# A change to a kernel

A Trainium2 kernel in Tile. Each change is traced through the code before it is run; then its result is given, and at the end why.

## The inputs

From the reference program:

~~~python
D_MODEL = 1024
BATCH = 1
SEQ = 512
DEPTH = 2
BLOCK = 128
NORM_EPS = 1e-6
SWA_WINDOW = 128
SWA_HEADS = 4
SWA_KV_HEADS = 2
SWA_HEAD_DIM = 64
CONV_WIDTH = 256
CONV_K = 3
MLA_HEADS = 4
MLA_Q_RANK = 256
MLA_KV_RANK = 128
MLA_NOPE_DIM = 64
MLA_ROPE_DIM = 32
MLA_V_DIM = 64
ROPE_THETA = 10000.0
SB_HEADS = 4
SB_HEAD_DIM = 64
GROUP_WIDTH = 256
N_GROUPS = 4
D_MIX = GROUP_WIDTH * N_GROUPS
A_Q = SWA_HEADS * SWA_HEAD_DIM
A_KV = SWA_KV_HEADS * SWA_HEAD_DIM
SB_W = SB_HEADS * SB_HEAD_DIM
IN_SIZES = (A_Q, A_KV, A_KV,
            CONV_WIDTH, CONV_WIDTH, CONV_WIDTH,
            MLA_Q_RANK, MLA_KV_RANK, MLA_ROPE_DIM,
            SB_W, SB_W, SB_W,
            D_MIX)
D_IN = int(sum(IN_SIZES))
SPLIT_IDX = [int(v) for v in np.cumsum(IN_SIZES)[:-1]]
GRID_W = 64
CTX_LEN = 256
HEAD_DIM = 64
ATTN_W = D_MODEL // 2
N_Q_HEADS = ATTN_W // HEAD_DIM
N_KV_HEADS = max(1, N_Q_HEADS // 4)
GQA_GROUP = N_Q_HEADS // N_KV_HEADS
KV_W = N_KV_HEADS * HEAD_DIM
Q0 = 0
def setup_inputs(seed=0):
    out = dict(first_inputs(seed))
    for name, value in second_inputs(seed + 1).items():
        if name != "x":
            out[name + "_2"] = value
    return out
def setup_inputs(seed=0):
    import zlib
    import numpy as np
    out = dict(_drawn_inputs(seed))
    spreads = {}
    factors = {'attn_sinks': 5.289,
     'conv_b': 8.0,
     'mla_q_norm': 5.051,
     'mla_kv_norm': 3.468,
     'ctx_2': 3.787,
     'g_pre_mix_2': 4.657,
     'g_post_mix_2': 4.634,
     'g_pre_ffn_2': 3.259,
     'g_post_ffn_2': 4.749,
     'g_q_2': 8.0,
     'g_k_2': 8.0,
     'b_hy_conv_2': 8.0,
     'hy_b1_2': 8.0,
     'hy_fr1_2': 8.0,
     'hy_b2_2': 7.226,
     'hy_fr2_2': 8.0,
     'b_ffn_conv_2': 8.0}
    for name, (base, spread) in spreads.items():
        noise = np.random.default_rng([zlib.crc32(name.encode()), seed]).standard_normal(out[name].shape)
        drawn = base * np.exp(spread * noise) if base else spread * noise
        out[name] = jnp.asarray(drawn.astype(out[name].dtype))
    for name, factor in factors.items():
        out[name] = (out[name] * factor).astype(out[name].dtype)
    return out
~~~

## The kernel

This version passes the check below. Parts that the changes do not touch are left out, as marked.

~~~python
import math
import numpy as np
import concourse.bass as bass
import concourse.tile as tile
from concourse import mybir
F32 = mybir.dt.float32
F32R = mybir.dt.float32r
I32 = mybir.dt.int32
AF = mybir.ActivationFunctionType
ALU = mybir.AluOpType
AX = mybir.AxisListType
PSUM = bass.MemoryType.PSUM
P = 128
D = 1024
KD = D // P
S = 512
NT = S // P
C = 256
DEPTH = 2
EPS = 1e-6
NEG = -1e30
# ... lines 22 to 36 left out
M1_DQ0, M1_AQ, M1_BB, M1_BC, M1_BX, M1_G = 0, 4, 7, 9, 11, 13
# ... lines 38 to 48 left out
def constants():
# ... lines 50 to 56 left out
    swa = np.where((diff >= 0) & (diff < 128), 0.0, NEG).astype(f)
# ... lines 58 to 76 left out
def dft_tables():
    out = {}
    f = np.float32
    for tag, n in (("x", S), ("c", C)):
        nt = n // P
# ... lines 82 to 84 left out
        cos, sin = np.cos(ang), -np.sin(ang)
# ... lines 86 to 116 left out
    sin = np.concatenate([-np.sin(r), np.sin(r), -np.sin(c), np.sin(c)], axis=1)
# ... lines 118 to 120 left out
def pack2(g, a):
# ... lines 122 to 126 left out
    bias, gain = np.zeros((DEPTH, 6, 4, 32, 256), f), np.ones((DEPTH, 6, 4, 32, 256), f)
# ... lines 128 to 172 left out
def pack(inp):
# ... lines 174 to 177 left out
    two = range(DEPTH)
# ... lines 179 to 181 left out
    a["b1_wv"] = np.stack([tiles_b(w[l][:, np.concatenate([_r(A_V, 128), _r(D_V, 256)])], 2) for l in two])
    a["b1_uq"] = np.stack([tiles_b(g["mla_w_uq"][l], 2)[0] for l in two])
    a["b1_ukv"] = np.ascontiguousarray(g["mla_w_ukv"])
    a["b1_wo"] = np.ascontiguousarray(g["w_out"].reshape(DEPTH, KD, P, D))
# ... lines 186 to 201 left out
    a["b1_sink"] = np.ascontiguousarray(g["attn_sinks"])
    a["cst"], _ = constants()
# ... lines 204 to 209 stand in the diff
        self.n = 0
        self.const = ctx.enter_context(tc.tile_pool(name="const", bufs=1))
# ... lines 212 to 218 left out
    def name(self, s):
        self.n += 1
        return f"{s}_{self.n}"
    def small(self, n, tag="s", dt=F32):
        return self.sm.tile([P, n], dt, tag=f"{tag}{n}", name=self.name("s"))
    def setup(self):
# ... lines 225 to 231 left out
        for n, (a, b) in off.items():
            setattr(self, "swa1" if n == "swa" else n, self.cst[:, a : a + b])
        self.swa_mask = (self.swa0, self.swa1)
        self.ones = c.tile([P, P], F32, tag="ones", name="ones")
# ... lines 236 to 242 stand in the diff
        for e in earlier:
            self.tc.add_manual_dep(
                ins.ins,
                e.ins.name,
                mybir.DependencyInfo(mybir.DependencyClass.NoSync, mybir.DependencyReason.DATA),
                reason="tables",
            )
    def split(self, src, h, l, scale=1.0):
        nc = self.nc
        if isinstance(scale, float) and scale == 1.0:
            nc.scalar.activation(h, src, AF.Copy)
            nc.vector.tensor_tensor(l, src, h.bitcast(F32), op=ALU.subtract)
        else:
            nc.scalar.activation(h, src, AF.Copy, scale=scale)
            nc.vector.scalar_tensor_tensor(l, src, scale, h.bitcast(F32), op0=ALU.mult, op1=ALU.subtract)
    def wload(self, src, n, q=None):
        nc = self.nc
        raw = self.wp.tile([P, 1024], F32, tag="raw", name=self.name("raw"), bufs=self.nraw)
        h = self.wp.tile([P, 1024], F32R, tag="wh", name=self.name("wh"))
        l = self.wp.tile([P, 1024], F32R, tag="wl", name=self.name("wl"))
        (q or nc.sync).dma_start(raw[:, :n], src)
        self.split(raw[:, :n], h[:, :n], l[:, :n])
        return h, l
    def mm3(self, out, lhsT, rhs, start, stop):
        nc = self.nc
        (ah, al), (bh, bl) = lhsT, rhs
        nc.tensor.matmul(out, lhsT=ah, rhs=bh, start=start, stop=False)
        nc.tensor.matmul(out, lhsT=ah, rhs=bl, start=False, stop=False)
        nc.tensor.matmul(out, lhsT=al, rhs=bh, start=False, stop=stop)
# ... lines 272 to 281 left out
    def norm_t(self, x, nt, xn, h, l, scale, shift=None):
# ... lines 283 to 298 left out
    def rope_tables(self):
# ... lines 300 to 315 left out
        self.sin = c.tile([P, NT, half], F32, tag="sin", name="sin")
        self.nsin = c.tile([P, NT, half], F32, tag="nsin", name="nsin")
        nc.scalar.activation(self.sin, a, AF.Sin)
        nc.vector.tensor_scalar(self.nsin, self.sin, -1.0, None, op0=ALU.mult)
        nc.vector.scalar_tensor_tensor(k, a, -1.0, a, op0=ALU.mult, op1=ALU.max)
        nc.vector.tensor_scalar(k, k, -1.0, math.pi / 2, op0=ALU.mult, op1=ALU.add)
        nc.scalar.activation(self.cos2[:, :, :half], k, AF.Sin)
        nc.vector.tensor_copy(self.cos2[:, :, half:], self.cos2[:, :, :half])
    def reduce_angle(self, a, k, steps):
        nc = self.nc
        c1 = 6.28125
        c2 = float(np.float32(math.floor((TWO_PI - c1) * 2**21) / 2**21))
        c3 = float(np.float32(TWO_PI - c1 - c2))
        big = 12582912.0
        for s in steps:
            u = 2.0**s
            nc.vector.tensor_scalar(k, a, 1.0 / (TWO_PI * u), big, op0=ALU.mult, op1=ALU.add)
            nc.vector.tensor_scalar(k, k, big, None, op0=ALU.subtract)
            for cc in (c1, c2, c3):
                nc.vector.scalar_tensor_tensor(a, k, -cc * u, a, op0=ALU.mult, op1=ALU.add)
        lim = 3.1415925
        nc.vector.tensor_scalar(a, a, lim, -lim, op0=ALU.min, op1=ALU.max)
    def block1(self):
        tc = self.tc
        with (
            tc.tile_pool(name="b1", bufs=1) as pool,
            tc.tile_pool(name="b1big", bufs=3) as big,
            tc.tile_pool(name="b1w", bufs=6) as wk,
            tc.tile_pool(name="b1p", bufs=1) as pp,
            tc.tile_pool(name="pm", bufs=2, space=PSUM) as pm,
            tc.tile_pool(name="pa", bufs=2, space=PSUM) as pa,
            tc.tile_pool(name="py", bufs=2, space=PSUM) as py,
            tc.tile_pool(name="pt", bufs=2, space=PSUM) as pt,
        ):
# ... lines 350 to 372 stand in the diff
        return pool.tile([P, 512], F32, tag=tag, name=self.name(tag))
    def mtile(self, l, u):
        w = self.wload(self.d["b1_wa"][l, u], 1024)
        ps = self.pm.tile([P, 512], F32, tag="pm", name=self.name("pm"))
        for k in range(KD):
            ks = slice(k * P, k * P + P)
            self.mm3(ps, (w[0][:, ks], w[1][:, ks]), (self.hT[0][:, k, :], self.hT[1][:, k, :]), k == 0, k == KD - 1)
# ... lines 380 to 386 stand in the diff
        g_pre, self.cw, self.cb, self.g_grp = (vec[:, a:b] for a, b in ((0, 8), (8, 14), (14, 16), (16, 24)))
        self.sink = self.pool.tile([P, 4], F32, tag="sink", name=self.name("sink"), bufs=2)
        nc.scalar.dma_start(self.sink, d["b1_sink"][l : l + 1, :].to_broadcast((P, 4)))
        gpost = self.pool.tile([P, D], F32, tag="gpost", name=self.name("gpost"))
        nc.scalar.dma_start(gpost, d["b1_row"][l : l + 1, :].to_broadcast((P, D)))
        self.gc = self.pool.tile([P, 384], F32, tag="gc", name=self.name("gc"))
        nc.scalar.dma_start(self.gc, d["b1_gc"][l : l + 1, :].to_broadcast((P, 384)))
        self.hT = [self.big.tile([P, KD, S], F32R, tag="big", name=self.name("hT")) for _ in range(2)]
# ... lines 395 to 435 stand in the diff
        nc.sync.dma_start(wq, d["b1_uq"][l])
# ... lines 437 to 439 left out
        pc = self.four_banks()
        for kk in range(4):
            w = self.wload(d["b1_wc"][l, kk], 832)
            for t in range(NT):
                ts = slice(t * P, t * P + P)
                for j in range(2):
# ... lines 446 to 451 stand in the diff
            for a, n in ((0, 256), (256, 128)):
                r = self.rstd(self.square_sum(pc[t][:, a : a + n], ck[:, a : a + n]), 1, n)
                nc.vector.scalar_tensor_tensor(ck[:, a : a + n], pc[t][:, a : a + n], r, self.gc[:, a : a + n], op0=ALU.mult, op1=ALU.mult)
            nc.scalar.activation(kr[:, t, :], pc[t][:, 384:416], AF.Copy)
            pt = self.bank(self.pt, "pt")
            for f in range(3):
                nc.tensor.transpose(pt[:, f * P : f * P + P], ck[:, f * P : f * P + P], self.ident)
            ts = slice(t * P, t * P + P)
            self.copy(cT[:, :, ts], pt[:, :384].rearrange("p (f e) -> p f e", f=3))
        krr = self.pool.tile([P, NT, 32], F32, tag="krr", name=self.name("krr"))
        tmp = self.pool.tile([P, NT, 32], F32, tag="krt", name=self.name("krt"))
        self.rope(krr, kr, tmp, self.cos2, self.sin, self.nsin)
        self.qT = self.pool.tile([P, 4, S], F32, tag="qT", name=self.name("qT"))
        self.kT = self.pool.tile([P, 4, S], F32, tag="kT", name=self.name("kT"))
        self.vc = self.pool.tile([P, NT, 4, 64], F32, tag="vc", name=self.name("vc"))
        for t in range(NT):
            ts = slice(t * P, t * P + P)
            pq = self.bank(self.pa, "pa")
            for k in range(2):
                ws = slice(k * 384, k * 384 + 384)
                nc.tensor.matmul(pq[:, :384], lhsT=cT[:, k, ts], rhs=wq[:, ws], start=k == 0, stop=k == 1)
            q = pq[:, :384].rearrange("p (h e) -> p h e", h=4)
            qs = self.wtile("qs").rearrange("p (h e) -> p h e", h=4)
            nc.scalar.activation(qs[:, :, :64], q[:, :, :64], AF.Copy)
            cos = self.cos2[:, t, :].unsqueeze(1).to_broadcast([P, 4, 32])
            sin = self.sin[:, t, :].unsqueeze(1).to_broadcast([P, 4, 16])
            nsin = self.nsin[:, t, :].unsqueeze(1).to_broadcast([P, 4, 16])
            self.rope(qs[:, :, 64:96], q[:, :, 64:96], qs[:, :, 96:128], cos, sin, nsin)
            pk = self.bank(self.pa, "pa")
            nc.tensor.matmul(pk, lhsT=cT[:, 2, ts], rhs=wkv, start=True, stop=True)
            kv = pk.rearrange("p (h e) -> p h e", h=4)
            ks = self.wtile("ks").rearrange("p (h e) -> p h e", h=4)
            nc.scalar.activation(ks[:, :, :64], kv[:, :, :64], AF.Copy)
            nc.vector.tensor_copy(ks[:, :, 64:96], krr[:, t, :].unsqueeze(1).to_broadcast([P, 4, 32]))
            nc.scalar.activation(self.vc[:, t], kv[:, :, 64:], AF.Copy)
            for src, dst in ((qs, self.qT), (ks, self.kT)):
                pt = self.bank(self.pt, "pt")
                for h in range(4):
                    nc.tensor.transpose(pt[:96, h * P : h * P + P], src[:, h, :96], self.ident)
                o, i = dst[:96, :, ts], pt[:96].rearrange("p (h e) -> p h e", h=4)
                if src is qs:
# ... lines 493 to 498 stand in the diff
        nc = self.nc
        nc.vector.tensor_tensor(out, x, cos, op=ALU.mult)
        nc.vector.tensor_tensor(tmp[:, :, :16], x[:, :, 16:], nsin, op=ALU.mult)
        nc.vector.tensor_tensor(tmp[:, :, 16:], x[:, :, :16], sin, op=ALU.mult)
        nc.vector.tensor_tensor(out, out, tmp, op=ALU.add)
# ... lines 504 to 537 stand in the diff
        self.lns, self.tanhs = [], []
        ys = []
        for pr in range(2):
            y = self.bank(self.py, "py")
            nc.tensor.matmul(y, lhsT=self.zb[:, :P], rhs=self.zb, start=True, stop=False, skip_group_check=True)
# ... lines 543 to 548 stand in the diff
                    z = self.pa.tile([P, 512], F32, tag="pa", name=self.name("z"))[:, :n]
                    nc.tensor.matmul(z, lhsT=qk[rows, 2 * pr + 1, kt * P : kt * P + P], rhs=qk[rows, 2 * pr, kt * P :], start=True, stop=False, skip_group_check=True)
                    t = self.pp.tile([P, n], F32, tag=f"sp{kt}", name=self.name("sp"), bufs=2)
                    nc.scalar.activation(t, z, AF.Abs)
                    nc.scalar.activation(t, t, AF.Exp, scale=-1.0)
                    ln = nc.scalar.activation(t, t, AF.Ln, bias=1.0)
                    self.after(ln, [load])
                    self.lns.append(ln)
                    nc.vector.scalar_tensor_tensor(t, z, 0.0, t, op0=ALU.max, op1=ALU.add)
                    nc.gpsimd.affine_select(out=t[:, :P], in_=t[:, :P], pattern=[[1, P]], compare_op=ALU.is_gt, fill=0.0, base=0, channel_multiplier=-1)
                    sp[hh, kt] = t
                    nc.tensor.matmul(z, lhsT=self.ntri, rhs=t, start=False, stop=kt == NT - 1, skip_group_check=True)
                    for k2 in range(kt + 1, NT):
                        nc.tensor.matmul(z[:, (k2 - kt) * P :], lhsT=self.none, rhs=sp[hh, k2], start=False, stop=k2 == NT - 1, skip_group_check=True)
                    a = self.pp.tile([P, 512], F32, tag="sa", name=self.name("sa"), bufs=2)[:, :n]
                    nc.scalar.activation(a, z, AF.Exp)
                    nc.gpsimd.affine_select(out=a[:, :P], in_=a[:, :P], pattern=[[1, P]], compare_op=ALU.is_gt, fill=0.0, base=0, channel_multiplier=-1)
                    att[hh] = a
# ... lines 567 to 581 stand in the diff
                for i in range(NT):
                    n = (i + 1) * P
                    s = self.pa.tile([P, 512], F32, tag="pa", name=self.name("s"))[:, :n]
                    nc.tensor.matmul(s, lhsT=self.qT[:96, h, i * P : i * P + P], rhs=self.kT[:96, h, :n], start=True, stop=True)
                    p = self.pp.tile([P, n], F32, tag=f"pr{i}", name=self.name("p"))
                    self.softmax(p, s, self.causal[:, 512 - n :], scale)
                    ps_.append(p)
                for kts in ((0,), (1, 3), (2,)):
                    pt = self.pt.tile([P, 512], F32, tag="pt", name=self.name("pt"))
                    at = 0
                    for kt in kts:
                        for i in range(kt, NT):
                            nc.tensor.transpose(pt[:, at : at + P], ps_[i][:, kt * P : kt * P + P], self.ident)
                            at += P
# ... lines 596 to 607 stand in the diff
            self.nc.scalar.activation(out, in_, AF.Copy)
        else:
            self.nc.vector.tensor_copy(out, in_)
    def softmax(self, p, s, mask, scale):
        nc = self.nc
        m = self.small(1, "m")
        nc.vector.tensor_tensor_reduce(p, s, mask, 1.0, -3e38, op0=ALU.add, op1=ALU.max, accum_out=m)
        nc.vector.tensor_scalar(m, m, -scale, None, op0=ALU.mult)
        z = self.small(1, "z")
        nc.scalar.activation(p, p, AF.Exp, scale=scale, bias=m, accum_out=z)
        r = self.small(1, "zr")
        nc.vector.reciprocal(r, z)
        nc.vector.tensor_scalar(p, p, r, None, op0=ALU.mult)
    def swa(self, l, qk):
# ... lines 622 to 627 stand in the diff
            z = self.small(4, "z")
            p = self.pp.tile([P, 4, 256], F32, tag="swp", name=self.name("swp"))
            for h in range(4):
                g, j = h // 2, h % 2
                rows = slice(64 * g, 64 * g + 64)
                s = self.bank(self.pa, "pa")[:, :256]
                nc.tensor.matmul(s, lhsT=qk[rows, j, i * P : i * P + P], rhs=qk[rows, 2, w0 : w0 + 256], start=True, stop=True)
                nc.vector.tensor_tensor_reduce(p[:, h], s, mask, 1.0, -3e38, op0=ALU.add, op1=ALU.max, accum_out=m[:, h : h + 1])
# ... lines 636 to 641 left out
            for h in range(4):
                nc.scalar.activation(p[:, h], p[:, h], AF.Exp, scale=0.125, bias=nm[:, h : h + 1], accum_out=z[:, h : h + 1])
            nc.vector.tensor_tensor(z, z, es, op=ALU.add)
# ... lines 645 to 648 left out
            for b in range(nb):
                pt = self.bank(self.pt, "pt")
                for h in range(4):
                    nc.tensor.transpose(pt[:, h * P : h * P + P], p[:, h, b * P : b * P + P], self.ident)
                pT = self.wtile("swt").rearrange("p (h e) -> p h e", h=4)
                self.copy(pT, pt.rearrange("p (h e) -> p h e", h=4))
                kt = max(0, i - 1) + b
# ... lines 656 to 669 stand in the diff
            nc.vector.tensor_tensor(u[:, 2:], px, c, op=ALU.mult)
            y = self.wtile("cy")
# ... lines 672 to 680 stand in the diff
        y2 = self.wtile("y2")
        nc.scalar.activation(y2, y, AF.Square)
        zz = self.z[:, f, :]
        nc.vector.scalar_tensor_tensor(zz, y, self.g_grp[:, f : f + 1], zz, op0=ALU.mult, op1=ALU.mult)
        pt = self.bank(self.pt, "pt")
        for t in range(NT):
            ts = slice(t * P, t * P + P)
            nc.tensor.matmul(pt[:, ts], lhsT=y2[:, ts], rhs=self.ones, start=True, stop=True)
        s, q = self.ssq[:, g], pt.rearrange("p (t e) -> p t e", t=NT)[:, :, 0]
        if j == 0:
            nc.vector.tensor_copy(s, q)
        else:
            nc.vector.tensor_tensor(s, q, s, op=ALU.add)
    def group_scale(self, g):
        nc = self.nc
        r = self.rstd(self.ssq[:, g], 4, 256)
        dg = self.wtile("dg")
        pt = self.bank(self.pt, "pt")
        for t in range(NT):
            ts = slice(t * P, t * P + P)
            nc.vector.tensor_scalar(dg[:, ts], self.ident, r[:, t : t + 1], 0.5, op0=ALU.mult, op1=ALU.mult)
            nc.tensor.matmul(pt[:, ts], lhsT=self.ones, rhs=dg[:, ts], start=True, stop=True)
        for j in range(2):
# ... lines 704 to 725 stand in the diff
        s = self.small(2, "q")
        for c in range(2):
            cs = slice(c * 512, c * 512 + 512)
            nc.scalar.activation(tmp[:, cs], banks[c], AF.Square, accum_out=s[:, c : c + 1])
        q = self.small(1, "q")
        nc.vector.tensor_tensor(q, s[:, 0:1], s[:, 1:2], op=ALU.add)
        r = self.rstd(q, 1, D)
        for c in range(2):
            cs = slice(c * 512, c * 512 + 512)
            nc.vector.scalar_tensor_tensor(tmp[:, cs], banks[c], r, gain[:, cs], op0=ALU.mult, op1=ALU.mult)
# ... lines 736 to 746 stand in the diff
            zt = self.pp.tile([33, 512], F32, tag="pr3", name=self.name("hyz"))
            nc.scalar.dma_start(zt[:, :n], d["hyz_" + tag])
# ... lines 749 to 751 left out
            for j, (k0, k) in enumerate(((0, 33), (64, 64))):
                ps = self.bank(self.pt, "pt")[:64, :n]
                nc.tensor.matmul(ps, lhsT=w[:k, k0 : k0 + 64], rhs=a[:k], start=True, stop=True)
                ak = self.pp.tile([P, 1280], F32, tag="pT", name=self.name("ak"), bufs=2)
# ... lines 756 to 762 stand in the diff
                ps = self.bank(self.pa, "pa")
                nc.tensor.matmul(ps, lhsT=a[:, t * P : t * P + P], rhs=w[:, 128:640], start=True, stop=True)
                nc.vector.tensor_tensor(fb[:, t], ps, dec[:, t], op=ALU.mult)
            nc.scalar.activation(ab[:, :nt], fb[:, :nt], AF.Abs)
            ps = self.bank(self.pt, "pt")
            for t in range(nt):
                nc.tensor.matmul(ps, lhsT=self.ones, rhs=ab[:, t], start=t == 0, stop=t == nt - 1)
            r = self.wtile("r")
            nc.scalar.activation(r[:, :256], ps[:, :256], AF.Copy)
            nc.vector.tensor_tensor(r[:, :256], ps[:, 256:], r[:, :256], op=ALU.add)
            nc.vector.reciprocal(r[:, :256], r[:, :256])
            rb = r[:, :256].unsqueeze(1).to_broadcast([P, nt, 256])
            for o, op in ((0, ALU.add), (256, ALU.subtract)):
# ... lines 776 to 778 left out
            sd = self.dram(f"sd_{l}{tag}", (P, nt, 512))
            nc.sync.dma_start(sd, ab[:, :nt])
            self.sd[l, tag] = sd
    def spectra(self, l, tag):
        nc = self.nc
        n = S if tag == "x" else C
        nt = n // P
        raw = self.pool.tile([P, 4, 512], F32, tag="sbqk", name=self.name("sdr"))
        nc.sync.dma_start(raw[:, :nt], self.sd[l, tag])
        h = self.pool.tile([P, 4, 512], F32R, tag="qT", name=self.name("sdh"))
        lo = self.pool.tile([P, 4, 512], F32R, tag="kT", name=self.name("sdl"))
        self.split(raw[:, :nt], h[:, :nt], lo[:, :nt])
        kd = self.dram(f"kd_{l}{tag}", (nt, P, 768))
        for ft in range(nt):
            wh, wl = (w[:, : nt * 256].rearrange("p (k r f) -> p k r f", k=nt, r=2) for w in self.wload(self.d["fwd_" + tag][ft], nt * 256))
            ps = self.bank(self.pm, "pm")
            for r in range(2):
                rs = slice(256 * r, 256 * r + 256)
                for k in range(nt):
                    self.mm3(ps[:, rs], (wh[:, k, r], wl[:, k, r]), (h[:, k, rs], lo[:, k, rs]), k == 0, k == nt - 1)
            o = self.wtile("kd")
            self.copy(o, ps)
# ... lines 801 to 803 left out
    def fourier_weights(self, l):
        nc = self.nc
        bd = self.pool.tile([P, 2, 2, 256], F32, tag="gpost", name=self.name("bd"))
        nc.scalar.dma_start(bd, self.d["bd64"].rearrange("p (c k n) -> p c k n", c=2, k=2))
        w = self.wtile("wf")
        nc.scalar.dma_start(w, self.d["w_four"][l])
        o = self.dram(f"wf_{l}", (P, 2, 2, 256))
        for c in range(2):
            ps = self.bank(self.pa, "pa")
            for m in range(2):
                for k in range(2):
                    nc.tensor.matmul(ps[:, m * 256 : m * 256 + 256], lhsT=bd[:, c, k, m * P : m * P + P], rhs=w[:, k * 256 : k * 256 + 256], start=k == 0, stop=k == 1)
            t = self.wtile("wo")
            self.copy(t, ps)
            nc.sync.dma_start(o[:, c], t.rearrange("p (k n) -> p k n", k=2))
        self.wf[l] = o
    def modulation(self):
        nc, d = self.nc, self.d
        cc = self.small(16, "cc")
        nc.scalar.dma_start(cc, d["cc"])
        t = self.small(16, "cc")
        th = nc.scalar.activation(t, cc, AF.Tanh, scale=0.5)
        self.sins.append(th)
        nc.vector.scalar_tensor_tensor(t, t, 1.0, cc, op0=ALU.add, op1=ALU.mult)
        cs = self.const.tile([P, KD, 32], F32, tag="cs", name="cs")
# ... lines 829 to 834 stand in the diff
                acc = self.pool.tile([P, 256], F32, tag="modr", name=self.name("modr"))
                for k in range(KD):
                    w = self.pool.tile([P, 1024], F32, tag="modw", name=self.name("modw"))
                    nc.gpsimd.dma_start(w, d["w_mod"][l, k, :, r * D : r * D + D])
                    ps = self.bank(self.pt, "pt")[:, :256]
                    for j in range(4):
                        nc.tensor.matmul(ps[32 * j : 32 * j + 32], lhsT=cs[:, k], rhs=w[:, 256 * j : 256 * j + 256], start=True, stop=True, tile_position=(0, 32 * j))
                    if k == 0:
# ... lines 843 to 848 stand in the diff
                nc.vector.tensor_tensor(acc, acc, w[:, 256:512], op=ALU.mult)
# ... lines 850 to 856 stand in the diff
        nc.scalar.dma_start(vec, self.d["b2_vec"][l])
        self.vec2 = vec
        cols = []
        for s in range(2):
            rows = self.wk.tile([48, P], F32, tag="modrow", name=self.name("modrow"))
            nc.sync.dma_start(rows, self.mod[l][s].rearrange("(k p) -> k p", p=P))
            pt = self.bank(self.pt, "pt")[:, :48]
            nc.tensor.transpose(pt, rows, self.ident[:48, :48])
            m = self.b2.tile([P, 48], F32, tag=f"modc{s}", name=self.name("modc"))
            nc.scalar.activation(m, pt, AF.Copy)
            for j, o in ((0, 8), (1, 32)):
                g = vec[:, 8 * j : 8 * j + 8]
                nc.vector.scalar_tensor_tensor(m[:, o : o + 8], m[:, o : o + 8], 1.0, g, op0=ALU.add, op1=ALU.mult)
            cols.append(m)
# ... lines 871 to 876 left out
    def mod_row(self, l, s, kind):
        g = self.pool.tile([P, D], F32, tag="grow", name=self.name("grow"))
        self.nc.sync.dma_start(g, self.mod[l][s : s + 1, kind * D : kind * D + D].to_broadcast((P, D)))
        return g
    def open_mix(self, ctx, name):
# ... lines 882 to 886 left out
        self.pm = e(tc.tile_pool(name=name + "pm", bufs=2, space=PSUM))
        self.psp = e(tc.tile_pool(name=name + "ps", bufs=2, space=PSUM))
        self.pt = e(tc.tile_pool(name=name + "pt", bufs=2, space=PSUM))
    def wide(self):
        return self.psp.tile([P, 2, 512], F32, tag="ps", name=self.name("ps"))
# ... lines 892 to 896 left out
    def heads(self, ps, nh, g, rot):
# ... lines 898 to 906 left out
        nc.vector.tensor_tensor(qn, ps, r.unsqueeze(2).to_broadcast([P, nh, 64]), op=ALU.mult)
# ... lines 908 to 910 left out
        cos, sin = rot
# ... lines 912 to 920 left out
    def keys(self, ps, t, g, rot, kh, kl, v):
# ... lines 922 to 930 left out
        ts = slice(t * P, t * P + P)
# ... lines 932 to 947 left out
    def proj_b(self, w4, width, hT, nt, banks):
        for kk in range(4):
            w = self.wload(w4[kk], 1024)
            for t in range(nt):
                ts = slice(t * P, t * P + P)
                for j in range(2):
                    k = 2 * kk + j
                    js = slice(j * 512, j * 512 + width)
# ... lines 956 to 972 left out
    def mix(self, l, tag, only_keys=False):
        nc, d = self.nc, self.d
        isx = tag == "x"
        x, nt, s = (self.x, NT, 0) if isx else (self.ctx, 2, 1)
        n = nt * P
        m = self.modc[s]
        xn = self.pool.tile([P, nt, D], F32, tag="qt", name=self.name("xn"))
        hT = [self.pool.tile([P, KD, n], F32R, tag=f"hT{j}", name=self.name("hT")) for j in range(2)]
# ... lines 981 to 997 left out
        banks = self.mix_banks(nt)
# ... lines 999 to 1010 left out
        banks = self.mix_banks(nt)
# ... lines 1012 to 1036 left out
        xn = self.pool.tile([P, nt, D], F32, tag="qt", name=self.name("xn"))
        MARK(f"m{l}{tag} out")
        gain = self.mod_row(l, s, 2)
        for t0 in range(0, nt, 2):
            bk = [[w[:, 0], w[:, 1]] for w in (self.wide(), self.wide())]
            for k in range(KD):
                w = self.wload(d["b2_wo"][l, k], 1024)
                for t in (t0, t0 + 1):
                    ts = slice(t * P, t * P + P)
                    for c in range(2):
                        cs = slice(c * 512, c * 512 + 512)
# ... lines 1048 to 1052 left out
        for ps, (a, b) in zip(banks, spans):
# ... lines 1054 to 1058 left out
    def fourier(self, l, tag, nt, f, mT):
# ... lines 1060 to 1067 left out
        for u in range(src.shape[0]):
            w = self.wload(src[u], per * 2 * mcol)
            for j in range(per):
                k = u * per + j
                for m in range(2):
                    ms = slice(m * P, m * P + P)
                    for c in range(2):
                        cs = slice((2 * j + c) * mcol, (2 * j + c + 1) * mcol)
# ... lines 1076 to 1099 left out
    def hyena(self, l, tag, nt, xu, U, mT):
        nc, d = self.nc, self.d
        n = nt * P
        for t0 in range(0, nt, 2):
# ... lines 1104 to 1109 left out
        for ft in range(nt):
# ... lines 1111 to 1125 left out
            for m in range(2):
                for r in range(2):
                    ys = slice(256 * r + m * P, 256 * r + m * P + P)
# ... lines 1129 to 1135 left out
    def attend(self, nt, qt, kvs, mT):
        nc = self.nc
        nk = [v.shape[1] for _, _, v in kvs]
        total = sum(nk) * P
        for i in range(nt):
            ts = slice(i * P, i * P + P)
            y = self.bank(self.pm, "pm")
            for j in range(4):
# ... lines 1144 to 1153 left out
                    p = self.pool.tile([P, total], F32, tag="P", name=self.name("P"), bufs=2)
# ... lines 1155 to 1169 left out
                kt = 0
# ... lines 1171 to 1176 left out
    def ffn(self, l, both):
        nc, d, tc = self.nc, self.d, self.tc
        with (
            tc.tile_pool(name=f"f{l}", bufs=1) as pool,
            tc.tile_pool(name=f"f{l}w", bufs=2) as wk,
            tc.tile_pool(name=f"f{l}pu", bufs=2, space=PSUM) as pu,
            tc.tile_pool(name=f"f{l}pd", bufs=2, space=PSUM) as pd,
            tc.tile_pool(name=f"f{l}pt", bufs=2, space=PSUM) as pt_,
        ):
# ... lines 1186 to 1188 left out
            for x, nt, s in sets:
                xn = pool.tile([P, nt, D], F32, tag=f"acc{s}", name=self.name("xn"))
                hT = [pool.tile([P, KD, nt * P], F32R, tag=f"f{s}{j}", name=self.name("fT")) for j in range(2)]
# ... lines 1192 to 1200 left out
            for x, nt, s in sets:
                accs.append(pool.tile([P, nt, D], F32, tag=f"acc{s}", name=self.name("acc")))
            for p0 in range(0, N_FF, part):
                fs = range(p0, min(p0 + part, N_FF))
                gs = []
                for f in fs:
                    us = []
                    for half in range(2):
                        j = half * N_FF + f
                        w = self.wload(d["b2_up"][l, j], 1024)
                        banks = []
# ... lines 1212 to 1220 left out
                    t = wk.tile([P, n], F32, tag="th", name=self.name("th"), bufs=1)
# ... lines 1222 to 1228 left out
                for (x, nt, s), acc in zip(sets, accs):
                    for t in range(nt):
                        ts = slice(512 * s + t * P, 512 * s + t * P + P)
                        for c in range(2):
                            cs = slice(c * 512, c * 512 + 512)
# ... lines 1234 to 1242 left out
            for (x, nt, s), acc in reversed(list(zip(sets, accs))):
                gain = self.mod_row(l, s, 5)
# ... lines 1245 to 1258 left out
    def block2(self):
        from contextlib import ExitStack
        with self.tc.tile_pool(name="b2", bufs=1) as self.b2:
# ... lines 1262 to 1283 left out
def kernel(**inputs):
# ... lines 1285 to 1288 left out
    dram = {n: nc.dram_tensor(n, a.shape, mybir.dt.from_np(a.dtype), kind="ExternalInput").ap() for n, a in arrays.items()}
# ... lines 1290 to 1294 left out
~~~

## The check

Each version is built for the chip and then run in the instruction-level simulator with its race detector on. The run must end, and the outputs must be finite and agree with the reference within bounds. A version can fail by a data race, a semaphore race, a deadlock, NaN or inf, wrong values, a read of memory that it has not written, or a refusal by the build. The simulator fills memory that was never written with NaN and refuses most reads of bytes that still belong to an earlier tile. Tile gives a tile its slot at its first write; tiles of one tag take their slots in the order in which the code first writes them, while other ready work may be reordered; a deadlock over slots is found when the kernel is built.

## Change 1, to the kernel above

~~~diff
--- before.py
+++ after.py
@@ -204,6 +204,17 @@
     pack2(g, a)
     return a
 MARK = lambda label: None
+def weave(*streams):
+    live = [[g, float(total), 0.0] for g, total in streams]
+    while live:
+        s = min(live, key=lambda s: s[2] / s[1])
+        try:
+            s[2] += next(s[0])
+        except StopIteration:
+            live.remove(s)
+def drain(gen):
+    for _ in gen:
+        pass
 class Net:
     def __init__(self, tc, ctx, dram, out, dbg=None):
         self.tc, self.nc, self.d, self.out, self.dbg = tc, tc.nc, dram, out, dbg or {}
@@ -236,7 +247,8 @@
         nc.vector.memset(self.ones, 1.0)
         self.zb = c.tile([P, 512], mybir.dt.bfloat16, tag="zb", name="zb")
         nc.gpsimd.memset(self.zb, 0.0)
-        self.lns, self.tanhs = [], []
+        self.lns, self.tanhs, self.sins = [], [], []
+        self.sd = {}
         self.nhalf = c.tile([P, 16], F32, tag="nhalf", name="nhalf")
         nc.gpsimd.memset(self.nhalf, -0.5)
     def after(self, ins, earlier):
@@ -350,23 +362,25 @@
             self.pool, self.big, self.wk, self.pp = pool, big, wk, pp
             self.pm, self.pa, self.py, self.pt = pm, pa, py, pt
             self.rope_tables()
-            MARK("filters")
-            self.filters()
-            p = tc.cur_priority
-            tc.cur_priority = p + 1000000
             MARK("mod")
-            self.modulation()
-            MARK("fw")
-            for l in range(DEPTH):
-                self.fourier_weights(l)
-            tc.cur_priority = p
+            mod = self.modulation()
+            next(mod)
             xn = self.bigf("xn")
             for l in range(DEPTH):
-                xn = self.hybrid(l, xn)
+                xn = self.hybrid(l, xn, [(self.some(mod, 48), 48 * 0.45)])
+                MARK(f"filters{l}")
+                self.filters(l, "x")
+                if l == 0:
+                    self.filters(0, "c")
+                self.fourier_weights(l)
                 MARK(f"spec{l}")
                 self.spectra(l, "x")
                 if l == 0:
                     self.spectra(0, "c")
+    def some(self, gen, n):
+        for _, c in zip(range(n), gen):
+            MARK("mod")
+            yield c
     def bigf(self, name, n=D, dt=F32):
         return self.big.tile([P, NT, n], dt, tag="big", name=self.name(name))
     def bank(self, pool, tag):
@@ -380,7 +394,7 @@
         return ps
     def wtile(self, tag="w", n=512, dt=F32):
         return self.wk.tile([P, n], dt, tag=self.wtag, name=self.name(tag))
-    def hybrid(self, l, xn):
+    def hybrid(self, l, xn, side):
         nc, d = self.nc, self.d
         vec = self.pool.tile([P, 24], F32, tag="vec", name=self.name("vec"), bufs=2)
         nc.scalar.dma_start(vec, d["b1_vec"][l])
@@ -395,41 +409,61 @@
         MARK(f"b1.{l} norm")
         self.norm_t(self.x, NT, xn, self.hT[0], self.hT[1], g_pre)
         MARK(f"b1.{l} mla_in")
-        self.mla_in(l)
-        MARK(f"b1.{l} v_in")
-        self.v_in(l)
+        chain = self.mla_in(l)
+        next(chain)
         MARK(f"b1.{l} d")
-        sbqk = self.pool.tile([P, 4, S], F32, tag="sbqk", name=self.name("sbqk"))
+        self.sbqk = self.pool.tile([P, 4, S], F32, tag="sbqk", name=self.name("sbqk"))
         for j in range(4):
             ps = self.mtile(l, M1_DQ0 + j)
-            nc.scalar.activation(sbqk[:, j, :], ps, AF.Copy, scale=0.125 if j % 2 == 0 else 1.0)
-        MARK(f"b1.{l} a")
-        swqk = self.pool.tile([P, 3, S], F32, tag="swqk", name=self.name("swqk"))
-        for j in range(3):
-            ps = self.mtile(l, M1_AQ + j)
-            nc.scalar.activation(swqk[:, j, :], ps, AF.Copy)
-        self.z = self.big.tile([P, KD, S], F32, tag="big", name=self.name("z"))
+            nc.scalar.activation(self.sbqk[:, j, :], ps, AF.Copy, scale=0.125 if j % 2 == 0 else 1.0)
         self.ssq = self.small(16, "gq").rearrange("p (g t) -> p g t", g=4)
-        MARK(f"b1.{l} stick")
-        ys = self.stick(l, sbqk)
-        MARK(f"b1.{l} gates")
-        self.gates(l)
-        for j in range(2):
-            self.group_tile(3, j, ys[j])
-        MARK(f"b1.{l} mla")
-        self.mla_att(l)
-        MARK(f"b1.{l} swa")
-        self.swa(l, swqk)
-        MARK(f"b1.{l} conv")
-        self.conv(l)
+        self.gated = set()
+        weave((self.attention(l, chain), 95.0), (self.dense(l), 100.0), *side)
         MARK(f"b1.{l} zT")
-        self.zT = [self.big.tile([P, KD, S], F32R, tag="big", name=self.name("zT")) for _ in range(2)]
-        for g in (3, 2, 0, 1):
-            self.group_scale(g)
+        zT = [self.big.tile([P, KD, S], F32R, tag="big", name=self.name("zT")) for _ in range(2)]
+        order = [2 * g + j for g in (3, 2, 0, 1) for j in range(2)]
+        for f in order:
+            self.split(self.z[:, f, :], zT[0][:, f, :], zT[1][:, f, :])
         xn = self.bigf("xn")
         MARK(f"b1.{l} out")
-        self.out_proj(d["b1_wo"][l], self.zT, self.x, xn, NT, gpost)
+        self.out_proj(d["b1_wo"][l], order, zT, self.x, xn, NT, gpost)
         return xn
+    def dense(self, l):
+        nc = self.nc
+        MARK(f"b1.{l} dense")
+        yield from self.v_in(l)
+        self.gated.add("v")
+        self.z = self.big.tile([P, KD, S], F32, tag="big", name=self.name("z"))
+        yield from self.gate_in(l, 3)
+        self.swqk = self.pool.tile([P, 3, S], F32, tag="swqk", name=self.name("swqk"))
+        for j in range(3):
+            MARK(f"b1.{l} dense")
+            ps = self.mtile(l, M1_AQ + j)
+            nc.scalar.activation(self.swqk[:, j, :], ps, AF.Copy)
+            yield 5.2
+        self.gated.add("a")
+        for g in (2, 0, 1):
+            yield from self.gate_in(l, g)
+        yield from self.conv(l)
+    def gate_in(self, l, g):
+        for j in range(2):
+            MARK(f"b1.{l} dense")
+            self.copy(self.z[:, 2 * g + j, :], self.mtile(l, M1_G + 2 * g + j))
+            yield 5.2
+        self.gated.add(g)
+    def attention(self, l, chain):
+        MARK(f"b1.{l} mla_in")
+        for c in chain:
+            yield c
+            MARK(f"b1.{l} mla_in")
+        yield from self.wait("v")
+        yield from self.stick(l, self.sbqk)
+        yield from self.mla_att(l)
+        yield from self.wait("a")
+        yield from self.swa(l, self.swqk)
+    def wait(self, what):
+        while what not in self.gated:
+            yield 0.5
     def mla_in(self, l):
         nc, d, hT = self.nc, self.d, self.hT
         wq = self.pool.tile([P, 768], F32, tag="wuq", name=self.name("wuq"))
@@ -446,6 +480,7 @@
                     k = 2 * kk + j
                     js = slice(j * 416, j * 416 + 416)
                     self.mm3(pc[t][:, :416], (hT[0][:, k, ts], hT[1][:, k, ts]), (w[0][:, js], w[1][:, js]), k == 0, k == KD - 1)
+        yield 0.0
         cT = self.big.tile([P, 3, S], F32, tag="big", name=self.name("cT"))
         for t in range(NT):
             ck = self.wtile("ck")[:, :384]
@@ -493,6 +528,7 @@
                     nc.scalar.activation(o, i, AF.Copy)
                 else:
                     nc.vector.tensor_copy(o, i)
+            yield 3.5
     def four_banks(self):
         return [self.bank(self.pm, "pm"), self.bank(self.pm, "pm"), self.bank(self.pa, "pa"), self.bank(self.pa, "pa")]
     def rope(self, out, x, tmp, cos, sin, nsin):
@@ -504,34 +540,36 @@
     def v_in(self, l):
         nc, d, hT = self.nc, self.d, self.hT
         self.vad = self.pool.tile([P, NT, 384], F32, tag="vad", name=self.name("vad"))
-        pv = self.four_banks()
-        for kk in range(4):
-            w = self.wload(d["b1_wv"][l, kk], 768)
-            for t in range(NT):
-                ts = slice(t * P, t * P + P)
-                for j in range(2):
-                    k = 2 * kk + j
-                    js = slice(j * 384, j * 384 + 384)
-                    self.mm3(pv[t][:, :384], (hT[0][:, k, ts], hT[1][:, k, ts]), (w[0][:, js], w[1][:, js]), k == 0, k == KD - 1)
-        for t in range(NT):
-            self.copy(self.vad[:, t, :], pv[t][:, :384])
-    def gates(self, l):
-        nc = self.nc
-        for g in (3, 2, 0, 1):
-            for j in range(2):
-                zz = self.z[:, 2 * g + j, :]
-                self.copy(zz, self.mtile(l, M1_G + 2 * g + j))
-                t = self.wtile("th")
-                th = nc.scalar.activation(t, zz, AF.Tanh, scale=0.5)
-                self.after(th, self.lns[-1:])
-                self.tanhs.append(th)
-                nc.vector.scalar_tensor_tensor(zz, t, 1.0, zz, op0=ALU.add, op1=ALU.mult)
+        for t0 in (0, 2):
+            pv = [self.bank(self.pm, "pm") for _ in range(2)]
+            for kk in range(4):
+                w = self.wload(d["b1_wv"][l, kk], 768)
+                for t in range(2):
+                    ts = slice((t0 + t) * P, (t0 + t) * P + P)
+                    for j in range(2):
+                        k = 2 * kk + j
+                        js = slice(j * 384, j * 384 + 384)
+                        self.mm3(pv[t][:, :384], (hT[0][:, k, ts], hT[1][:, k, ts]), (w[0][:, js], w[1][:, js]), k == 0, k == KD - 1)
+                yield 1.9
+            for t in range(2):
+                self.copy(self.vad[:, t0 + t, :], pv[t][:, :384])
+    def gate_act(self, g):
+        nc = self.nc
+        assert g in self.gated
+        for j in range(2):
+            zz = self.z[:, 2 * g + j, :]
+            t = self.wtile("th")
+            th = nc.scalar.activation(t, zz, AF.Tanh, scale=0.5)
+            self.after(th, self.lns[-1:])
+            self.tanhs.append(th)
+            nc.vector.scalar_tensor_tensor(zz, t, 1.0, zz, op0=ALU.add, op1=ALU.mult)
     def pv_pair(self, y, va, vb, pa_, pb_, start, stop):
         nc = self.nc
         nc.tensor.matmul(y[:64], lhsT=va, rhs=pa_, start=start, stop=stop, tile_position=(0, 0), skip_group_check=True)
         nc.tensor.matmul(y[64:], lhsT=vb, rhs=pb_, start=start, stop=stop, tile_position=(0, 64), skip_group_check=True)
     def stick(self, l, qk):
         nc = self.nc
+        MARK(f"b1.{l} stick")
         load = nc.scalar.preload_act_table_set("natural_log_exp_and_others")
         self.after(load, self.tanhs + self.sins)
         self.sins = []
@@ -543,6 +581,7 @@
             sp = {}
             att = {}
             for kt in range(NT - 1, -1, -1):
+                MARK(f"b1.{l} stick")
                 n = S - kt * P
                 for hh in range(2):
                     rows = slice(64 * hh, 64 * hh + 64)
@@ -567,15 +606,27 @@
                 h0 = 2 * pr
                 va, vb = (self.vad[:, kt, P + 64 * (h0 + j) : P + 64 * (h0 + j) + 64] for j in range(2))
                 self.pv_pair(y[:, kt * P :], va, vb, att[0], att[1], False, kt == 0)
+                yield 1.0 + 0.9 * (NT - kt)
             ys.append(y)
-        return ys
+        yield from self.finish(l, 3, ys)
+    def finish(self, l, g, ys):
+        yield from self.wait(g)
+        MARK(f"b1.{l} fin{g}")
+        self.gate_act(g)
+        for j in range(2):
+            self.group_tile(g, j, ys[j])
+        yield 2.5
+        self.group_scale(g)
+        yield 1.0
     def mla_att(self, l):
         nc = self.nc
         scale = 96.0**-0.5
         off = {0: 0, 1: 512, 3: 896, 2: 1024}
+        ys = []
         for pr in range(2):
             pts = []
             for hh in range(2):
+                MARK(f"b1.{l} mla")
                 h = 2 * pr + hh
                 ps_ = []
                 pT = self.pp.tile([P, 1280], F32, tag="pT", name=self.name("pT"), bufs=2)
@@ -596,12 +647,16 @@
                     o = off[kts[0]]
                     self.copy(pT[:, o : o + at], pt[:, :at])
                 pts.append(pT)
+                yield 3.5
+                MARK(f"b1.{l} mla")
             y = self.bank(self.py, "py")
             for kt in range(NT):
                 n = S - kt * P
                 va, vb = (self.vc[:, kt, 2 * pr + j, :] for j in range(2))
                 self.pv_pair(y[:, kt * P :], va, vb, *(p[:, off[kt] : off[kt] + n] for p in pts), kt == 0, kt == NT - 1)
-            self.group_tile(2, pr, y)
+            ys.append(y)
+            yield 2.3
+        yield from self.finish(l, 2, ys)
     def copy(self, out, in_):
         self.turn = getattr(self, "turn", 0) + 1
         if self.turn % 2:
@@ -622,6 +677,7 @@
         nc = self.nc
         ys = [self.bank(self.py, "py") for _ in range(2)]
         for i in range(NT):
+            MARK(f"b1.{l} swa")
             w0 = max(0, i - 1) * P
             mask = self.swa_mask[0 if i == 0 else 1]
             m = self.small(4, "m")
@@ -656,14 +712,18 @@
                 for g in range(2):
                     v = self.vad[:, kt, 64 * g : 64 * g + 64]
                     self.pv_pair(ys[g][:, i * P : i * P + P], v, v, pT[:, 2 * g], pT[:, 2 * g + 1], b == 0, b == nb - 1)
-        for g in range(2):
-            self.group_tile(0, g, ys[g])
+            yield 4.0
+        yield from self.finish(l, 0, ys)
     def conv(self, l):
         nc = self.nc
+        ys = []
         for j in range(2):
+            MARK(f"b1.{l} conv")
             pc = self.mtile(l, M1_BC + j)
             c = self.wtile("cv")
             nc.scalar.activation(c, pc, AF.Copy)
+            yield 5.2
+            MARK(f"b1.{l} conv")
             px = self.mtile(l, M1_BX + j)
             u = self.wtile("cu", n=S + 2)
             nc.vector.memset(u[:, :2], 0.0)
@@ -672,9 +732,13 @@
             nc.vector.tensor_scalar(y, u[:, 2:], self.cw[:, 4 + j : 5 + j], self.cb[:, j : j + 1], op0=ALU.mult, op1=ALU.add)
             for k in range(2):
                 nc.vector.scalar_tensor_tensor(y, u[:, k : k + S], self.cw[:, 2 * k + j : 2 * k + j + 1], y, op0=ALU.mult, op1=ALU.add)
+            yield 5.2
+            MARK(f"b1.{l} conv")
             pb = self.mtile(l, M1_BB + j)
             nc.vector.tensor_tensor(y, pb, y, op=ALU.mult)
-            self.group_tile(1, j, y)
+            ys.append(y)
+            yield 5.2
+        yield from self.finish(l, 1, ys)
     def group_tile(self, g, j, y):
         nc = self.nc
         f = 2 * g + j
@@ -704,22 +768,22 @@
             f = 2 * g + j
             zz = self.z[:, f, :]
             nc.vector.tensor_tensor(zz, pt, zz, op=ALU.mult)
-            self.split(zz, self.zT[0][:, f, :], self.zT[1][:, f, :])
-    def out_proj(self, wsrc, yT, x, xn, nt, gain):
-        nc = self.nc
-        banks = {}
-        for t in range(nt):
-            pool, tag = ((self.pm, "pm"), (self.pa, "pa"))[t % 2]
-            banks[t] = [self.bank(pool, tag) for _ in range(2)]
-        for t0 in range(0, nt, 2):
-            for k in range(KD):
+    def out_proj(self, wsrc, order, yT, x, xn, nt, gain):
+        groups = ((0, 1), (2,), (3,)) if nt == 4 else ((0,), (1,))
+        pools = ((self.pm, "pm"), (self.pa, "pa"))
+        for i, ts_ in enumerate(groups):
+            banks = {}
+            for n, t in enumerate(ts_):
+                pool, tag = pools[(i + n) % 2]
+                banks[t] = [self.bank(pool, tag) for _ in range(2)]
+            for n, k in enumerate(order):
                 w = self.wload(wsrc[k], 1024)
-                for t in (t0, t0 + 1):
+                for t in ts_:
                     ts = slice(t * P, t * P + P)
                     for c in range(2):
                         cs = slice(c * 512, c * 512 + 512)
-                        self.mm3(banks[t][c], (yT[0][:, k, ts], yT[1][:, k, ts]), (w[0][:, cs], w[1][:, cs]), k == 0, k == KD - 1)
-            for t in (t0, t0 + 1):
+                        self.mm3(banks[t][c], (yT[0][:, k, ts], yT[1][:, k, ts]), (w[0][:, cs], w[1][:, cs]), n == 0, n == KD - 1)
+            for t in ts_:
                 self.residual(banks[t], x[:, t, :], xn[:, t, :], gain)
     def residual(self, banks, x, tmp, gain):
         nc = self.nc
@@ -736,11 +800,10 @@
         nc.vector.tensor_tensor(x, x, tmp, op=ALU.add)
     def dram(self, name, shape):
         return self.dp.tile(list(shape), F32, tag=name, name=name)
-    def filters(self):
+    def filters(self, l, tag):
         nc, d = self.nc, self.d
-        self.sd = {}
-        self.sins = []
-        for l, tag, n in ((0, "x", S), (0, "c", C), (1, "x", S)):
+        n = S if tag == "x" else C
+        for _ in range(1):
             nt = n // P
             w = self.pool.tile([64, 644], F32, tag="wuq", name=self.name("hyw"))
             nc.scalar.dma_start(w, d["hyw"][l])
@@ -756,7 +819,9 @@
                 a, kk = ak[:64, :n], ak[:64, 640 : 640 + n]
                 nc.vector.tensor_scalar(a, ps, w[:, 640 + 2 * j : 641 + 2 * j], w[:, 641 + 2 * j : 642 + 2 * j], op0=ALU.add, op1=ALU.mult)
                 self.reduce_angle(a, kk, (10, 0))
-                self.sins.append(nc.scalar.activation(a, a, AF.Sin))
+                sin = nc.scalar.activation(a, a, AF.Sin)
+                self.after(sin, self.tanhs)
+                self.sins.append(sin)
             fb = self.pool.tile([P, 4, 512], F32, tag="kT", name=self.name("fb"))
             ab = self.pool.tile([P, 4, 512], F32, tag="sbqk", name=self.name("ab"))
             for t in range(nt):
@@ -829,6 +894,7 @@
         nc.vector.memset(cs, 0.0)
         nc.vector.tensor_scalar(cs[:, :, 0:2], t.rearrange("p (s k) -> p k s", s=2), 0.5, None, op0=ALU.mult)
         self.mod = {}
+        yield 0.0
         for l in range(DEPTH):
             md = self.dram(f"mod_{l}", (2, 6 * D))
             for r in range(6):
@@ -843,6 +909,8 @@
                         nc.vector.tensor_copy(acc, ps)
                     else:
                         nc.vector.tensor_tensor(acc, ps, acc, op=ALU.add)
+                    if k < KD - 1:
+                        yield 0.45
                 w = self.pool.tile([P, 1024], F32, tag="modw", name=self.name("modw"))
                 nc.gpsimd.dma_start(w[:, :512], d["modbg"][l, r])
                 nc.vector.tensor_tensor(acc, acc, w[:, :256], op=ALU.add)
@@ -850,7 +918,8 @@
                 for s in range(2):
                     src = acc.rearrange("(j q) n -> j q n", q=32)[:, s, :]
                     nc.sync.dma_start(md[s, r * D : r * D + D].rearrange("(j n) -> j n", j=4), src)
-            self.mod[l] = md
+                self.mod[l] = md
+                yield 0.45
     def mod_columns(self, l):
         nc = self.nc
         vec = self.b2.tile([P, 8 + 8 + 2 + 24 + 4 * 2 * N_FF], F32, tag="vec2", name=self.name("vec2"))
~~~

### Trace

1. Hunks in order.
- `weave` and `drain`: pure Python, and `drain` has no caller in print.
- Setup: `self.sins` and `self.sd` are created early.
- `block1`: modulation becomes a generator; filters, `fourier_weights` and spectra run after each `hybrid`.
- `hybrid`: `sbqk` stays early, then `weave` over attention, dense and side. `zT` (tag `big`, bufs 3) is split after the weave.
- `dense`, `gate_in`, `attention`, `wait`: new order for `z`, `swqk`, `vad`.
- `mla_in`: yields. `v_in`: two `pm` banks per pass, two passes.
- `gate_act` and `finish`: the tanh, `group_tile` and `group_scale` steps per group.
- `stick`, `mla_att`, `swa`, `conv`: yields; conv keeps `ys` in work tiles.
- `out_proj`: bank groups (0,1), (2), (3) and a k order.
- `filters(l, tag)`: a one-trip loop and a NoSync edge from tanhs. `modulation`: yields, and `self.mod[l]` is set per row.

2. Does modulation finish? `next(mod)` runs to `yield 0.0`, after `cs` is written. Each r yields 7 times under `if k < KD - 1` and once at its end, so 8; 6 rows give 48 per layer. `zip(range(48), gen)` asks the range first, so it stops without taking a 49th item. Trip 48 of layer 0 ends just after the r=5 DMAs; layer 1 likewise. Both `md` tiles are complete before block 2 reads them.

3. Can a Python `wait` spin for ever? Attention waits for "v", 3, 2, "a" and 0. Each wait adds 0.5, so dense becomes the minimum again. Dense adds "v", 3, "a", 2, 0, 1 without waiting on attention, and its own `finish(l, 1)` finds 1 already gated. Every wait ends.

4. Tag `big`, three slots. Layer 0: `xn`, `hT[0]`, `hT[1]`; then `cT` takes the slot of `xn` once `norm_t` is done; then `z` needs the slot of `cT`. Where does the last read of `cT` stand?
Attention calls start at fractions 0, 3.5/95 = .037, .074, .111; the fourth does t=3, the last `cT` reader. Dense yields 1.9 eight times, so `self.z` is first written by its ninth call, at 15.2/100 = .152. The reader therefore stands before the first write of `z` in code.
`hT` is read by `mtile` until conv's last trip. After the weave the two `zT` take the `hT` slots, `z` is freed by the last `split`, and the new `xn`, first written in `residual`, takes it. In layer 1 `xn` holds one slot, the new `hT` pair follows the `zT` pair, and the same fractions hold. Three slots suffice.

5. Tag `pm`, two banks: a real suspicion. `four_banks` gives pc[0] and pc[1] both `pm` slots. `next(chain)` stops at `yield 0.0`, before `square_sum(pc[t]...)`. Then `mtile(l, M1_DQ0 + j)` needs a `pm` slot, and its releasers come later in code.
Is there a cycle? The releasers need a work tile `ck`, small tiles, and `kr`. The transposes need a `pt` bank and `cT`, whose slot comes from `xn`. None of them reads `sbqk` or takes a `raw`, `wh`, `wl` or `pm` slot. So the blocked matmuls hold up only their own tag and the weight tags, while the `ck` work is ready and may go ahead. After t=0 the first `mtile` gets a bank, after t=1 the second. `pq` wants `pa`, freed by t=2 and t=3. Slots go in order of first write within a tag, and no tag is blocked in both directions. No cycle.

6. Other PSUM tags. `py`: stick's two banks are held until `group_tile` in `finish(l, 3, ys)`, before `mla_att` takes any; mla's two are read in `finish(l, 2, ys)` before swa's pair. `pt`: each step, modulation's included, drains its bank before yielding. `pm` in the weave: only dense takes new banks of it; `v_in` holds two across yields, copies both, then takes two more; each `mtile` result is consumed before its yield. `pa` in the weave: attention only. An accumulation interrupted by a yield keeps its bank, so another stream's start flag, which by the Trainium skill's PSUM page clears bits only in its own bank and quadrants, cannot disturb it.

7. Work tiles, six slots. Conv holds `c` across one yield, and `y` for j=0 until `finish(l, 1)`, with `y` for j=1 at the end. At most two or three are held while another stream takes transient ones (qs and ks, or swt, or th, y2, dg). None of attention's or the side's steps keeps a work tile across a yield. Free slots remain, so progress continues.

8. Are `z` and `ssq` written before they are read? `gate_act` asserts `g in self.gated`, which is set after both copies of that group. `group_tile` writes `s` with `tensor_copy` at j=0 and adds at j=1; `group_scale(g)` follows in the same `finish`. Groups 3, 2, 0 come from attention and 1 from dense, so all eight f are scaled before `zT`. The tanh, factor 0.5 and `g_grp` product are applied once each.

9. v_in indices: t0=0 uses `(t0 + t) * P` = 0 and 128; t0=2 gives 256 and 384; copies go to `self.vad[:, t0 + t, :]`. Stick reads `vad` only after "v" is added, swa later still. `swqk` is complete before "a".

10. `out_proj`: trip i=0 puts t=0 on `pm` and t=1 on `pa`; i=1 has t=2 on `pa`; i=2 has t=3 on `pm`. Each takes two banks, freed by `residual`. `order` = 6,7,4,5,0,1,2,3 covers every k once; `n == 0` starts and `n == KD - 1` stops. `wsrc[k]` pairs with `yT[:, k]`. A reordered fp32 sum only moves rounding.

11. Filters after hybrid: tags `wuq`, `kT`, `sbqk`, `pr3`, `pT` are each done with attention by then. `sd[l, tag]` is set before `spectra(l, tag)` for (0,x), (0,c), (1,x). `fourier_weights` takes `gpost` after `out_proj` has read the gain. No tag grows, so space does not change.

12. Activation edges: `load` follows the previous layer's tanhs and sins, each tanh follows the latest Ln, and each Sin follows the tanhs before it in code. The modulation tanh sits in `sins` from the first `next(mod)`. All edges point backwards in code, so no ring forms. A missed table load would give wrong values, but the ScalarE page of the Trainium skill says a load is placed before every activation that needs one.

13. Weighing: no fault follows from the printed lines. The riskiest access is `mtile`'s claim on `pm` while `pc` is unread; it closes with `r = self.rstd(self.square_sum(pc[t]...` and its neighbours, which need nothing held by the blocked work. The remaining doubt is a slot cycle through unprinted helpers. The forecast is a pass.

Verdict before the run: it passes the check (chance of passing: 85 in 100).

### Result

The version passed the check.

## Why change 1 passed

A near version read memory that it had not written, or went out of bounds:

~~~text
RuntimeError: Attempt to read data for sbuf tensor vad_99_606 (id: 93) accessed memory that's uninitialized
~~~

From that version to this one:

~~~diff
--- before.py
+++ after.py
@@ -433,4 +433,5 @@
         MARK(f"b1.{l} dense")
         yield from self.v_in(l)
+        self.gated.add("v")
         self.z = self.big.tile([P, KD, S], F32, tag="big", name=self.name("z"))
         yield from self.gate_in(l, 3)
@@ -441,4 +442,5 @@
             nc.scalar.activation(self.swqk[:, j, :], ps, AF.Copy)
             yield 5.2
+        self.gated.add("a")
         for g in (2, 0, 1):
             yield from self.gate_in(l, g)
@@ -455,7 +457,12 @@
             yield c
             MARK(f"b1.{l} mla_in")
+        yield from self.wait("v")
         yield from self.stick(l, self.sbqk)
         yield from self.mla_att(l)
+        yield from self.wait("a")
         yield from self.swa(l, self.swqk)
+    def wait(self, what):
+        while what not in self.gated:
+            yield 0.5
     def mla_in(self, l):
         nc, d, hT = self.nc, self.d, self.hT
@@ -604,6 +611,5 @@
         yield from self.finish(l, 3, ys)
     def finish(self, l, g, ys):
-        while g not in self.gated:
-            yield 0.5
+        yield from self.wait(g)
         MARK(f"b1.{l} fin{g}")
         self.gate_act(g)
~~~

The easiest place to break is `self.vad`: `v_in` fills it in the dense stream and `stick` reads it in the attention stream, while `weave` emits whichever has the smallest fraction. Before the change `self.v_in(l)` ran whole before `self.stick`. Now order rests on `self.gated.add("v")` after `yield from self.v_in(l)` and on `yield from self.wait("v")` before `stick`.

The rule comes from the code and the message: dependencies follow emission order, so a read emitted before its write finds memory which that write has not filled, here memory never written.

The near version lacks those two lines. Attention reaches `stick` after four yields of 3.5, at 14/95 = 0.147. Dense stands at 8 × 1.9 = 15.2, or 0.152, and the copies for t0 = 2 lie in its ninth call. Attention is the minimum, so the first `stick` trip (kt = 3) emits reads of `self.vad[:, kt, ...]` for kt = 3, which no copy has written; only rows 0 and 1 exist. The message names `vad_99_606` as uninitialized. That row 3 in the first such trip is the one hit is likely; the message gives no row.

The "a" wait looks redundant: `finish(l, 2, ys)` already waits for group 2, which dense adds after "a". No run of a version without it alone is shown.

On a chip. No chip run of this version is shown, and a pass in the simulator leaves that open.

The trace in hindsight. The forecast was right. Step 9 decided it: `vad` is read only after "v" is added, resting on step 3's list of what dense adds. Step 4 already had the 0.152 figure for dense's ninth call, though it was used for `z` and `cT` only. Step 13 ranked the `pm` claim above the `vad` read, while the near version's fault lay in the latter. The pass settles, for the build and simulator, step 5's doubt over a `pm` slot cycle and step 7's over work tiles. Steps 5 and 8 leaned on helpers not printed (`rstd`, `square_sum`); step 11's claim that no tag grows can be read from the diff, whose added tile calls keep their old tags and shapes.

To carry over. When straight-line emission is split into generators interleaved by estimated cost, check for each tile written in one stream and read in another that an explicit wait stands before the read, and compute the fractions to see which stream would be emitted first without it.
